# Convolution, mixture-of-experts, latent attention, and gated-recurrence with sparse-attention layers over 256 tokens

A Trainium2 kernel in Tile, and a series of changes to it. Each change is traced through the code, then its result is given.

The kernel keeps the hidden state transposed in `hT` and runs `conv`, `moe(0)`, `mla`, `moe(1)` and `block2` over it, with TensorE matmuls into PSUM banks and ScalarE and VectorE doing the elementwise work. Most weights are streamed from a fixed `plan`: `take` pops the oldest load from `ready` and `ahead` tops `ready` up to `self.depth` with DMAs on the sync queue. Those loads, `hT`, `self.hp`, `xg` and most large activations share the slots of tag `w` in pool `wp`; a slot comes free after its tile's last reader. Each `moe` runs sixteen rounds of four experts through `gate_up` and `down`, gathers a new `xg` in odd rounds but the last, and after round 7 runs the dynamic loop in `overflown` for experts with more than `CAP` tokens. Semaphores and slot waits are generated from the traced accesses, and `in_order` fixes the order on chosen engines.

## The inputs

The reference program's inputs, by name, type and shape:

~~~text
x: float32 [1, 256, 1024]
meta_tokens: float32 [16, 1024]
norm_mix_g: float32 [2, 1024]
norm_ffn_g: float32 [2, 1024]
conv_w_in: float32 [1, 1024, 3072]
conv_w: float32 [1, 3, 1, 1024]
conv_w_out: float32 [1, 1024, 1024]
kv_norm_g: float32 [1024]
w_dkv: float32 [1024, 320]
ckv_norm_g: float32 [256]
w_ukv: float32 [256, 2048]
w_dq: float32 [1, 1024, 384]
cq_norm_g: float32 [1, 384]
w_uq: float32 [1, 384, 1536]
w_o: float32 [1, 1024, 1024]
w_grp: float32 [2, 1024, 8]
w_exp: float32 [2, 1024, 64]
w_gate: float32 [2, 64, 1024, 256]
w_up: float32 [2, 64, 1024, 256]
w_down: float32 [2, 64, 256, 1024]
final_norm_g: float32 [1024]
pre_norm_2: float32 [2, 1024]
post_norm_2: float32 [2, 1024]
w_in_2: float32 [2, 1024, 7704]
hgrn_lb_logits_2: float32 [2, 1024]
hgrn_out_norm_2: float32 [2, 128]
cmp_pos_k_2: float32 [2, 32, 128]
cmp_w1_k_2: float32 [2, 4096, 128]
cmp_b1_k_2: float32 [2, 128]
cmp_w2_k_2: float32 [2, 128, 128]
cmp_pos_v_2: float32 [2, 32, 128]
cmp_w1_v_2: float32 [2, 4096, 128]
cmp_b1_v_2: float32 [2, 128]
cmp_w2_v_2: float32 [2, 128, 128]
w_out_2: float32 [2, 2048, 1024]
~~~

## The kernel

This version passes the check below. Parts that the changes do not touch are left out, as marked.

~~~python
from contextlib import ExitStack, contextmanager
from itertools import chain
import numpy as np
import concourse.bass as bass
import concourse.tile as tile
from concourse import mybir
from concourse.bass import ds
F32 = mybir.dt.float32
BF16 = mybir.dt.bfloat16
F32R = mybir.dt.float32r
I32 = mybir.dt.int32
U32 = mybir.dt.uint32
AF = mybir.ActivationFunctionType
ALU = mybir.AluOpType
AX = mybir.AxisListType
PSUM = bass.MemoryType.PSUM
D = 1024
KT = 8
S = 256
META = 16
T = META + S
TILES = ((0, 16), (16, 128), (144, 128))
NE = 64
FE = 256
CAP = 32
BIG = 512
MAXOV = 16
EPS = 1e-6
NEG = -1e30
WSLOT = KT * T
WBUFS = 19
LEVELS = (64, 32, 16, 8, 4, 2)
SPLITS = (("hq", 1024), ("hf", 1024), ("hi", 1024), ("hz", 1024), ("nq", 1024), ("kc", 256), ("vc", 256),
          ("ks", 256), ("vs", 256), ("kw", 256), ("vw", 256), ("ng", 24), ("nz", 1024))
OFF = {}
_o = 0
for _n, _w in SPLITS:
    OFF[_n] = _o
    _o += _w
def const_arrays():
    f = np.float32
    p = np.arange(128)
    c0, c1, c2 = {}, {}, {}
# ... lines 44 to 48 left out
    c1["iota1"] = np.tile(np.arange(1, CAP + 1)[None], (128, 1))
    c1["emask"] = (p[:, None] // CAP == np.arange(4)[None])
    c1["pcol1"] = p[:, None] + np.ones((1, 1))
    c1["iota64"] = np.tile(np.arange(64)[None], (128, 1))
    c1["thr"] = np.tile(CAP * np.arange(1, 9)[None], (128, 1))
    ev, cv = np.meshgrid(np.arange(64), np.arange(1, 9), indexing="ij")
    c1["ovbase"] = np.tile((ev * BIG + cv * CAP).reshape(1, -1), (128, 1))
# ... lines 56 to 74 left out
    c2["cval"] = np.stack([(p >= 31), np.ones(128)], 1)
    half = 16
    inv = f(500000.0) ** (f(-2.0) * np.arange(half, dtype=f) / f(32))
    for nm, pos in (("b", np.arange(S)), ("c", np.minimum(16 * n + 31, S - 1))):
        ang = (pos.astype(f)[:, None] * inv[None, :]).astype(f)
# ... lines 80 to 100 left out
class Builder:
    def __init__(self, tc, a, out, lays, stop=None, dbg=None):
        self.tc, self.nc, self.a, self.out = tc, tc.nc, a, out
        self.lays = lays
        self.stop, self.dbg = stop, dbg
        self.ev = 0
    def wload(self, src, kt, cols):
        w = self.wp.tile([128, WSLOT], F32, name="w", tag="w")
        v = w[:, :kt * cols].rearrange("p (k c) -> p k c", k=kt)
        self.nc.sync.dma_start(out=v, in_=src.rearrange("(k p) c -> p k c", p=128))
        return v
    def wload_flat(self, src):
        w = self.wp.tile([128, WSLOT], F32, name="w", tag="w")[:, :KT * 256]
        self.nc.sync.dma_start(out=w, in_=src)
        return w
    def wload_four(self, src):
        w = self.wp.tile([128, WSLOT], F32, name="w", tag="w")[:, :KT * 256]
        self.nc.sync.dma_start(out=w.rearrange("p (e k m) -> p e k m", e=4, k=2), in_=src)
        return w
    def half(self, name, dt=F32):
        if name in self.halves:
            return self.halves.pop(name)
        w = self.wp.tile([128, WSLOT], dt, name=name, tag="w")
        self.halves[name] = w[:, 1024:2048]
        return w[:, :1024]
    def slot(self, name, n=T, dt=F32):
        w = self.wp.tile([128, WSLOT], dt, name=name, tag="w")
        return w[:, :KT * n].rearrange("p (k t) -> p k t", k=KT)
    def ahead(self, n):
        while self.plan_i < len(self.plan) and len(self.ready) < n:
            self.ready.append(self.plan[self.plan_i]())
            self.plan_i += 1
    def take(self):
        self.ahead(1)
        w = self.ready.pop(0)
        self.taken += 1
        self.ahead(self.depth)
        return w
    def make_plan(self):
        a, P = self.a, []
        kinds = self.kinds = {}
        def dense(src, c0, n, kind=self.split_w, g=None):
            k = src.shape[0] // 128
            P.append(lambda: self.wload(src[:, c0:c0 + n], k, n))
            kinds[len(P) - 1] = lambda w: kind(w, self.vec[g] if g else None)
        def moe(layer, following):
            for q in range(NE // 4):
                if q == NE // 4 - EARLY:
# ... lines 149 to 166 left out
        def first_mla():
            dense(a["w_dkv"], 0, 256, g="kv")
            dense(a["w_dq"][0], 0, 256, g="mix1")
        moe(0, first_mla)
        dense(a["w_dq"][0], 256, 128, g="mix1")
        dense(a["w_dkv"], 256, 64, self.split_rope, "kv")
        for src, i, n in (("ukv", 0, 1024), ("uq", 0, 384), ("uq", 1, 384), ("uq", 2, 384), ("ukv", 1, 1024), ("uq", 3, 384)):
            if src == "ukv":
                dense(a["w_ukv"], n * i, n, g="ckv")
            else:
                dense(a["w_uq"][0], n * i, n, self.split_heads, "cq0")
        for half in range(2):
            for g in range(2):
                dense(a["w_o"][0, 512 * half:512 * half + 512], 512 * g, 512)
        moe(1, lambda: [dense(a["w_in_2"][0], OFF["hq"] + c, 256) for c in (0, 256)])
        for l in range(2):
            for nm, c0, n in ORDER2[l == 0:]:
# ... lines 184 to 187 left out
                else:
                    for c in range(c0, c0 + n, 256):
                        dense(a["w_in_2"][l], OFF[nm] + c, 256)
            for half in range(2):
                for g in range(4):
                    s = a["w_out_2"][l, 1024 * half:1024 * half + 1024]
                    dense(s, 256 * g, 256)
        self.plan, self.plan_i, self.ready, self.halves = P, 0, [], {}
        self.taken, self.parts = 0, []
        self.depth = DEPTH['conv']
        self.nscr = (1, 6)
    def copy(self, out, in_, eng=None, scale=1.0):
        if eng is None:
            self.ev += 1
            eng = "av"[self.ev % 2]
        if eng == "a":
            f = AF.Copy if isinstance(scale, float) else AF.Identity
            self.nc.scalar.activation(out=out, in_=in_, func=f, scale=scale)
        elif isinstance(scale, float):
            self.nc.vector.tensor_copy(out, in_)
        else:
            self.nc.vector.tensor_scalar(out, in_, scale, None, op0=ALU.mult)
    def mm(self, out, lhsT, rhs, start, stop):
        self.nc.tensor.matmul(out, lhsT, rhs, start=start, stop=stop)
    def bank(self, tag="mm"):
        return self.pp.tile([128, 512], F32, name=tag, tag=tag, bufs=self.banks.get(tag))
    def banked(self, name, **tags):
        self.banks = tags
        return self.tc.tile_pool(name=name, bufs=1, space=PSUM)
# ... lines 217 to 235 left out
    def presplit(self, n):
        while len(self.parts) < n and self.taken in self.kinds:
            f = self.kinds[self.taken]
            self.parts.append(f(self.take()))
    def take_split(self):
        self.presplit(2)
        return self.parts.pop(0)
    def split_w(self, w, g):
        K, n = w.shape[1], w.shape[2]
        return self.split(w, *[t[:, :K * n].rearrange("p (k c) -> p k c", k=K) for t in self.pair()], g)
    def pair(self):
        return [self.wp.tile([128, WSLOT], F32R, name="w" + x, tag="w") for x in "hl"]
    def split_heads(self, w, g):
        pair = [t[:, :3 * 384].rearrange("p (k c) -> p k c", k=3) for t in self.pair()]
        src = w.rearrange("p k (h c) -> p k h c", c=192)
        for lo, hi, o in ((0, 128, slice(0, 256)), (128, 192, slice(256, 384))):
            self.split(src[:, :, :, lo:hi], *[t[:, :, o].rearrange("p k (h c) -> p k h c", h=2) for t in pair], g)
        return pair
    def split_rope(self, w, g):
        pair = [self.half("wk", F32R).rearrange("p (k j c) -> p k j c", k=KT, j=2) for _ in range(2)]
        for k in range(KT):
            self.copy(w[:, k], w[:, k], "a", g[:, k:k + 1])
# ... lines 258 to 260 left out
    def dense(self, out, w, x, ws, xs=slice(None), start=True, stop=True):
        K = w[0].shape[1]
        for k in range(K):
            for a, (l, r) in enumerate(((w[0], x[0]), (w[0], x[1]), (w[1], x[0]))):
                self.mm(out, l[:, k, ws], r[:, k, xs], start and k == a == 0, stop and k == K - 1 and a == 2)
    def split_x(self, name, src, n, g=None, new=None):
        l, h = self.slot(name, n, F32R), self.slot(name + "h", n, F32R)
        for k in range(KT):
            x = src[:, k]
# ... lines 270 to 285 left out
    def total(self, terms, n, tag="mm"):
        ps = self.bank(tag)
        for i, t in enumerate(terms):
            self.mm(ps[:, :n], self.ones, t, i == 0, i == len(terms) - 1)
        return ps[:, :n]
    def column(self, row, tiles, pool, name):
        c = pool.tile([128, len(tiles)], F32, name=name, tag=name)
# ... lines 293 to 298 left out
    def scratch(self, pool):
        def maker(tag, bufs):
            return lambda name, shape: pool.tile(shape, F32, name=name, tag=tag, bufs=bufs)
        return maker("big", self.nscr[0]), maker("small", self.nscr[1])
# ... lines 303 to 315 left out
    def in_order(self, *engines, after=False):
# ... lines 317 to 319 left out
        for e in engines:
            last = [i for i in traced[:n] if i.engine == e.engine][-1:] if after else []
            mine = last + [i for i in traced[n:] if i.engine == e.engine]
            for a, b in zip(mine, mine[1:]):
                self.tc.add_manual_dep(b, a.name, mybir.DependencyInfo(
                    mybir.DependencyClass.NoSync, mybir.DependencyReason.DATA), reason="in_order")
    def exp_ln(self):
        self.tc.keep_in_program_order(self.nc.scalar.preload_act_table_set("natural_log_exp_and_others"))
    def mark(self, label):
        if MARKS is not None:
            MARKS.append((int(self.nc.get_next_instruction_name().split("-")[1]), label))
    def dump(self, name, ap):
        if self.dbg and name in self.dbg:
            self.nc.sync.dma_start(out=self.dbg[name], in_=ap)
    def build(self):
        nc, tc, a = self.nc, self.tc, self.a
        with ExitStack() as st:
# ... lines 337 to 339 left out
            self.wp = st.enter_context(tc.tile_pool(name="wp", bufs=WBUFS))
            with ExitStack() as s1:
                self.start(st, s1)
                self.conv()
                self.dump("h1", self.hT)
                if self.stop == "conv":
                    return
                self.moe(0)
                self.dump("h2", self.hT)
                if self.stop == "moe0":
                    return
                self.mla()
                self.dump("h3", self.hT)
                if self.stop == "mla":
                    return
                self.moe(1)
                self.dump("h4", self.hT)
                if self.stop == "moe1":
                    return
            self.block2()
    def load_consts(self, pool, i):
        c = pool.tile([128, self.a[f"const{i}"].shape[1]], F32, name=f"const{i}")
        self.nc.sync.dma_start(out=c, in_=self.a[f"const{i}"])
        self.c.update({k: c[:, o:o + n] for k, (o, n) in self.lays[i].items()})
    def start(self, st, s1):
        nc, tc, a = self.nc, self.tc, self.a
        self.kp = kp = st.enter_context(tc.tile_pool(name="kp", bufs=1))
        self.cp = cp = s1.enter_context(tc.tile_pool(name="c1", bufs=1))
        self.c, self.vec = {}, {}
        self.mark("load")
        self.exp_ln()
        self.hT = self.slot("hT")
        with self.banked("ldp", mm=4) as self.pp:
            xs = []
            for i, (t0, n) in enumerate(TILES):
                x = self.half("x")
                nc.sync.dma_start(out=x[:n], in_=a["meta_tokens"] if i == 0 else a["x"][0, t0 - META:t0 - META + n])
                xs.append(x[:n])
# ... lines 378 to 380 left out
            self.eps = kp.tile([128, 1], F32, name="eps")
            nc.vector.memset(self.eps, EPS)
            self.three = kp.tile([128, 1], F32, name="three")
            nc.vector.memset(self.three, 1.5)
            self.load_vectors(0, (
                ("mix", a["norm_mix_g"]), ("ffn", a["norm_ffn_g"]), ("conv", a["conv_w"][0, :, 0, :]),
                ("kv", a["kv_norm_g"]), ("fin", a["final_norm_g"]), ("ckv", a["ckv_norm_g"]), ("cq", a["cq_norm_g"])))
            self.ahead(self.depth)
            for k in range(KT):
                p = self.bank()
                for (t0, n), x in zip(TILES, xs):
                    nc.tensor.transpose(p[:, t0:t0 + n], x[:, 128 * k:128 * k + 128], self.ident[:n, :n])
                self.copy(self.hT[:, k], p[:, :T])
    def load_vectors(self, i, table):
        nc = self.nc
        raw = self.cp.tile([128, 128], F32, name=f"raw{i}")
        cols = self.kp.tile([128, 128], F32, name=f"vec{i}")
        o = 0
        for name, v in table:
            L = v.shape[0] if len(v.shape) == 2 else 1
            n = int(np.prod(v.shape)) // 128
            rows = v.rearrange("(k p) -> k p" if len(v.shape) == 1 else "l (k p) -> (l k) p", p=128)
            nc.sync.dma_start(out=raw[o:o + n], in_=rows)
            for l in range(L):
                self.vec[name + (str(l) if len(v.shape) == 2 else "")] = cols[:, o + l * n // L:o + (l + 1) * n // L]
            o += n
        p = self.bank()
        nc.tensor.transpose(p[:, :o], raw[:o], self.ident[:o, :o])
        self.copy(cols[:, :o], p[:, :o])
    def start_more(self):
        nc, a, cp = self.nc, self.a, self.cp
        self.load_vectors(1, (
            ("pre", a["pre_norm_2"]), ("post", a["post_norm_2"]), ("lb", a["hgrn_lb_logits_2"]),
            ("out", a["hgrn_out_norm_2"]), ("b1k", a["cmp_b1_k_2"]), ("b1v", a["cmp_b1_v_2"])))
        self.gpk = []
        for l in range(2):
            self.gpk.append(cp.tile([128, KT], F32, name=f"gpk{l}"))
            nc.sync.dma_start(out=self.gpk[l], in_=a["norm_ffn_g"][l].rearrange("(p k) -> p k", k=KT))
        self.gg = self.kp.tile([128, KT], F32, name="gg")
        nc.vector.tensor_mul(self.gg, self.vec["fin"], self.vec["pre0"])
        self.lower_bounds(self.kp)
        self.load_consts(cp, 1)
        self.ones16 = cp.tile([128, 128], BF16, name="ones16")
        nc.gpsimd.tensor_copy(self.ones16, self.ones)
        self.before16 = cp.tile([128, 128], BF16, name="before16")
        nc.gpsimd.tensor_copy(self.before16, self.c["before"])
    def only2(self, hT):
        nc, tc = self.nc, self.tc
        with ExitStack() as st:
            self.make_plan()
            self.wp = st.enter_context(tc.tile_pool(name="wp", bufs=WBUFS))
# ... lines 432 to 440 left out
    def add_h(self, k, ps, t0=0):
        self.nc.vector.tensor_add(self.hT[:, k, t0:], self.hT[:, k, t0:], ps)
    def conv(self):
        nc, tc, a = self.nc, self.tc, self.a
        V = nc.vector
        self.mark("conv")
        with tc.tile_pool(name="cv", bufs=1) as cp, self.banked("cvp", mm=5, lg=1, tp=2) as self.pp:
            new = self.scratch(cp)[1]
            hn = self.split_x("hn", self.hT, T, self.vec["mix0"], new)
            self.presplit(2)
            cw = [self.vec[f"conv{s}"] for s in range(3)]
            r, r2 = [cp.tile([128, T], F32, name=nm) for nm in ("r", "r2")]
            yh, yl = self.slot("yh", T, F32R), self.slot("yl", T, F32R)
            for g in range(4):
                if g == 1:
                    self.start_more()
                cs = cp.tile([128, 2, T], F32, name="cs", bufs=2)
                z = cp.tile([128, 2, T + 2], F32, name="z", bufs=2)
# ... lines 459 to 490 left out
    def router(self, layer, new, lgt, tpt):
# ... lines 492 to 497 left out
        rt = self.cp.tile([128, KT, 72], F32, name="rt", tag="rt")
        nc.scalar.dma_start(out=rt[:, :, 0:8], in_=a["w_grp"][layer].rearrange("(k p) e -> p k e", p=128))
        nc.scalar.dma_start(out=rt[:, :, 8:72], in_=a["w_exp"][layer].rearrange("(k p) e -> p k e", p=128))
        with self.in_order(V, after=True):
            V.tensor_tensor(out=rt, in0=rt, in1=g[:, :, None].to_broadcast([128, KT, 72]), op=ALU.mult)
        self.hp = [[self.half("hp0" if n < 128 else "hp", F32R).rearrange("t (k p) -> t k p", k=KT) for _ in "hl"]
                   for _, n in self.tiles]
        if b0 == 0:
# ... lines 506 to 525 left out
        lgs = self.cp.tile([72, T], F32, name="lgs", tag="lgs")[:, :nT]
        self.copy(lgs, lg[:72, :nT], "a")
        pl = self.bank(tpt)
        self.L = self.cp.tile([128, 3, 72], F32, name="L", tag="L")
# ... lines 530 to 534 left out
        self.ssum = self.cp.tile([128, 3], F32, name="ssum", tag="ssum")
# ... lines 536 to 544 left out
    def by_tile(self, out, p, n):
        nt, first = len(self.tiles), int(self.b0 == 0)
        if first:
            self.nc.vector.tensor_copy(out[:META, 0], p[:META, 0:n])
        self.nc.vector.tensor_copy(out[:, first:nt], p[:, n * first:n * nt].rearrange("p (i c) -> p i c", c=n))
# ... lines 550 to 560 left out
    def route(self, mp, rp):
        nc, c = self.nc, self.c
        V = nc.vector
        def tl(name, shape, dt=F32):
            p = mp if name in ("cm", "code", "counts", "wt", "g5") else rp
            return p.tile(shape, dt, name=name, tag=name)
# ... lines 567 to 570 left out
    def keep_busy(self, n):
        p = self.bank("idle")
        for i in range(n):
            self.nc.tensor.transpose(p[:, 128 * (i % 4):128 * (i % 4) + 128], self.ident, self.ident)
    def choose(self, mp, tl):
        nc, c = self.nc, self.c
        V = nc.vector
        tiles, b0, nt, nT = self.tiles, self.b0, len(self.tiles), self.nT
        first = int(tiles[0][1] < 128)
        L = self.L[:, :nt]
# ... lines 581 to 589 left out
        V.tensor_copy(gf, gi[:, :, 0:1])
        oh = tl("oh", [128, nt, 8])
        i64 = c["iota64"]
        V.tensor_tensor(out=oh, in0=i64[:, None, 0:8].to_broadcast([128, nt, 8]),
                        in1=gf.to_broadcast([128, nt, 8]), op=ALU.is_equal)
        tmp = tl("tmp8", [128, nt, 8, 8])
        V.tensor_tensor(out=tmp, in0=L[:, :, 8:72].rearrange("p i (g e) -> p i e g", g=8),
                        in1=oh[:, :, None, :].to_broadcast([128, nt, 8, 8]), op=ALU.mult)
        ein = tl("ein", [128, nt, 8])
        V.tensor_reduce(out=ein, in_=tmp, axis=AX.X, op=ALU.add)
# ... lines 600 to 627 left out
    def weigh(self, tl, oh2, asg, cm, L, gm, em):
        nc, c = self.nc, self.c
        V = nc.vector
# ... lines 631 to 670 left out
    def select(self, mp, j):
        nt = len(self.tiles)
        sel = mp.tile([128, nt, 8 * CAP], F32R, name="sel", bufs=2)
# ... lines 674 to 678 left out
    def overflow(self, mp, counts):
        nc, c = self.nc, self.c
        V = nc.vector
        big = self.slot("ovl", 256).rearrange("p k t -> p (k t)")
        fl, rk, scr = [big[:, 512 * i:512 * i + 512] for i in range(3)]
        fl = fl.rearrange("p (e c) -> p e c", e=NE)
        thr = c["thr"][:, None, :].to_broadcast([128, NE, 8])
        V.tensor_tensor(out=fl, in0=counts[:, :, None].to_broadcast([128, NE, 8]), in1=thr, op=ALU.is_gt)
        fl2 = fl.rearrange("p e c -> p (e c)")
        V.tensor_tensor_scan(out=rk, data0=self.ones[:, 0:1].to_broadcast([128, NE * 8]), data1=fl2, initial=0.0,
                             op0=ALU.mult, op1=ALU.add)
        cnt = mp.tile([1, 1], I32, name="cnt")
        V.tensor_copy(cnt, rk[0:1, NE * 8 - 1:NE * 8])
        V.scalar_tensor_tensor(fl2, rk, c["pcol1"], fl2, op0=ALU.is_equal, op1=ALU.mult)
        ov = mp.tile([128, 2], F32, name="ov")
        V.scalar_tensor_tensor(scr, fl2, 1.0, c["ovbase"], op0=ALU.mult, op1=ALU.mult, accum_out=ov[:, 0:1])
        V.scalar_tensor_tensor(scr.rearrange("p (e c) -> p e c", e=NE), fl, 1.0, thr, op0=ALU.mult, op1=ALU.mult,
                               accum_out=ov[:, 1:2])
        V.tensor_sub(ov[:, 1:2], ov[:, 0:1], ov[:, 1:2])
        V.tensor_scalar(ov[:, 1:2], ov[:, 1:2], 1.0 / BIG, None, op0=ALU.mult)
        p = self.bank("pc")
        for j in range(2):
            self.mm(p[:, MAXOV * j:MAXOV * j + MAXOV], ov[:MAXOV, j:j + 1].to_broadcast([MAXOV, 128]),
                    self.ident[:MAXOV, :MAXOV], True, True)
        ovb = mp.tile([128, MAXOV], F32, name="ovb")
        V.tensor_copy(ovb, p[:, :MAXOV])
        ove = mp.tile([1, MAXOV], I32, name="ove")
        V.tensor_copy(ove, p[0:1, MAXOV:2 * MAXOV])
        return cnt, ovb, ove
    def gather(self, sel, nE, tag="pa", eng=None):
        M = CAP * nE
        xg = self.slot("xg", M)
        kb = 2 if nE > 1 else KT
        for k0 in range(0, KT, kb):
            self.gather2(xg, k0, kb, sel, M, tag, eng)
        return xg
# ... lines 715 to 723 left out
    def enter(self, sel, take):
        xg, ws, pg = self.slot("xg", 8 * CAP), take(), self.bank("pg")
        for i in range(KT // 2 + 1):
            if i < KT // 2:
# ... lines 728 to 734 left out
    def gate_up(self, mp, xg, o, rcol, take, nE, pg=None):
        nc = self.nc
        M = CAP * nE
        first = int(pg is not None)
        pg = pg if first else self.bank("pg")
        for j in range(first, 2):
            ws = take()
            for k in range(KT):
                for e in range(nE):
                    r = CAP * e
                    self.mm(pg[r:r + CAP, 256 * j:256 * j + 256], xg[:, k, o + r:o + r + CAP], ws[e][:, 256 * k:256 * k + 256],
                            k == 0, k == KT - 1)
        sg = mp.tile([128, 256], F32, name="sg", tag="sg", bufs=2)
# ... lines 748 to 750 left out
    def down(self, mp, sg, selT, gcol, take, nE, by_expert=False):
        nc = self.nc
        M = CAP * nE
        pt = self.bank("pt")
        for c in range(2):
            nc.tensor.transpose(pt[:, M * c:M * c + M], sg[:M, 128 * c:128 * c + 128], self.ident[:M, :M])
        st = mp.tile([128, 2, 128], F32, name="st", tag="st", bufs=2)
        self.copy(st[:, :, :M], pt[:, :2 * M].rearrange("p (c m) -> p c m", c=2), "v")
        pd = [self.bank("pd") for _ in range(2)]
        ws = take()
        order = [(h, c, e) for h in range(2) for c in range(2) for e in range(nE)]
        if by_expert:
            order.sort(key=lambda x: x[2])
        for h, c, e in order:
            self.mm(pd[h][CAP * e:CAP * e + CAP], st[:, c, CAP * e:CAP * e + CAP], ws[e][:, c, 512 * h:512 * h + 512],
                    c == 0, c == 1)
        if nE > 1:
            oh, ol = [self.half("o", F32R) for _ in "hl"]
        else:
            oh, ol = [self.slot("o1" + x, 128, F32R).rearrange("p k c -> p (k c)") for x in "hl"]
        for h in range(2):
            d = slice(512 * h, 512 * h + 512)
            nc.scalar.activation(out=oh[:M, d], in_=pd[h][:M], func=AF.Identity, scale=gcol[:M])
            nc.vector.scalar_tensor_tensor(ol[:M, d], pd[h][:M], gcol[:M], oh[:M, d].bitcast(F32), op0=ALU.mult, op1=ALU.subtract)
        for k in range(KT):
            p = self.bank("pc")
            for a, o in enumerate((oh, ol)):
                self.mm(p[:, :self.nT], o[:M, 128 * k:128 * k + 128], selT, a == 0, a == 1)
            self.add_h(k, p[:, :self.nT], self.b0)
    def moe(self, layer):
        self.mark(f"route{layer}")
        self.depth = DEPTH["moe"] + layer
        self.ahead(self.depth)
        nc, tc, c = self.nc, self.tc, self.c
        V = nc.vector
        with tc.tile_pool(name="mo", bufs=1) as mp:
            NQ = NE // 4
            four = lambda: [self.take() for _ in range(4)]
            with ExitStack() as st:
                with tc.tile_pool(name="rt", bufs=1) as rp:
                    with self.banked("mop", mm=6, idle=1) as self.pp:
                        sel, weigh = self.route(mp, rp)
                    self.mark(f"experts{layer}")
                    self.pp = st.enter_context(self.banked("moq", pa=2, pg=1, pt=1, pd=2, pc=2))
                    self.depth = DEPTH["experts"]
                    with self.in_order(nc.tensor, after=True):
                        xg, pg = self.enter(sel, four)
                    with self.in_order(V, after=True):
                        code, counts = weigh()
                mq = st.enter_context(tc.tile_pool(name="me", bufs=1))
                with self.in_order(nc.scalar, V, after=True):
                    to = self.slots4(mq, sel, 0)
                for q in range(NQ):
                    last = q == NQ - 1
                    if last:
                        self.depth = DEPTH["over"]
                    with self.in_order(nc.scalar, V, after=True):
                        if q % 2 and not last:
                            sel = self.select(mp, (q + 1) // 2)
                        if not last:
                            nto = self.slots4(mq, sel, q + 1)
                        sg = self.gate_up(mq, xg, 128 * (q % 2), to[2], four, 4, None if q else pg)
                        if last:
                            self.exp_ln()
                        if q % 2 and not last:
                            xg = self.gather(sel, 8)
                        self.down(mq, sg, *to[:2], four, 4, last)
                        to = nto
                    if q == NQ - EARLY - 1:
                        self.presplit(2)
                    if q == 1:
                        over = self.overflow(mq, counts)
                    if q == NQ // 2 - 1:
                        self.mark(f"over{layer}")
                        self.overflown(mq, layer, code, over)
                        self.mark(f"experts{layer}b")
    def to_slots(self, mp, sel, m, weigh, cols):
        nc, n = self.nc, self.nT
        p = self.bank("pt")
        for i, (t0, nt) in enumerate(self.tiles):
            o = t0 - self.b0
            nc.tensor.transpose(p[:m, o:o + nt], sel[:nt, i].bitcast(F32), self.ident[:nt, :nt])
        weigh(p[:m, T:T + cols])
        s = mp.tile([128, n], F32R, name="selT", bufs=2)
        self.copy(s[:m], p[:m, :n], "a")
        return s[:m], p[:m, T:T + cols]
    def slots4(self, mp, sel, q):
        V = self.nc.vector
        sel = sel[:, :, 128 * (q % 2):128 * (q % 2) + 128]
        def weigh(out):
            for i, (t0, n) in enumerate(self.tiles):
                self.mm(out, sel[:n, i].bitcast(F32), self.g5[:n, i, q], i == 0, i == len(self.tiles) - 1)
        s, w = self.to_slots(mp, sel, 128, weigh, 5)
        g = mp.tile([128, 6], F32, name="gcol", bufs=3)
# ... lines 845 to 847 left out
    def overflown(self, mp, layer, code, over):
        nc, tc, c = self.nc, self.tc, self.c
        V = nc.vector
        cnt, ovb, ove = over
        nt = len(self.tiles)
        n = nc.values_load(cnt[0:1, 0:1], min_val=0, max_val=MAXOV)
        with tc.For_i(0, n, 1) as it:
            e = nc.sync.value_load(ove[0:1, ds(it, 1)], min_val=0, max_val=NE - 1)
            base = mp.tile([128, 1], F32, name="base")
            V.tensor_copy(base, ovb[:, ds(it, 1)])
            sel = mp.tile([128, nt, CAP], F32R, name="selo")
            V.tensor_tensor(out=sel, in0=self.cm[:, :, 0:CAP], in1=self.cm[:, :, 0:CAP], op=ALU.not_equal)
            parts = [mp.tile([128, nt, CAP], F32, name=f"selo{j}") for j in (1, 2)]
            for i, (t0, m) in enumerate(self.tiles):
                for j, s in enumerate(parts):
                    V.tensor_scalar(s[:m, i], c["iota1"][:m], base[:m], code[:m, i, j:j + 1],
                                    op0=ALU.add, op1=ALU.is_equal)
                V.tensor_add(sel[:m, i], parts[0][:m, i], parts[1][:m, i])
            a = self.a
            names = iter(("w_gate", "w_up"))
            gu = lambda: [self.wload_flat(a[next(names)][layer, ds(e, 1)].rearrange("o (p k) m -> p (o k m)", p=128))]
            dn = lambda: [self.wload(a["w_down"][layer, ds(e, 1)].rearrange("o f d -> (o f) d"), 2, D)]
            def weigh(out):
                for i, (t0, m) in enumerate(self.tiles):
                    for j, s in enumerate(parts):
                        self.mm(out[:, 0:1], s[:m, i], self.wt[:m, i, j:j + 1], i == j == 0, i == nt - 1 and j == 1)
                for i, (t0, m) in enumerate(self.tiles):
                    self.mm(out[:, 1:2], sel[:m, i].bitcast(F32), self.wt[:m, i, 2:3], i == 0, i == nt - 1)
            selT, w = self.to_slots(mp, sel, CAP, weigh, 2)
            g = mp.tile([128, 2], F32, name="gcolo")
            V.tensor_copy(g[:CAP], w)
            sg = self.gate_up(mp, self.gather(sel, 1), 0, g[:, 1:2], gu, 1)
            self.down(mp, sg, selT, g[:, 0:1], dn, 1)
    def mla(self):
        nc, tc, c = self.nc, self.tc, self.c
        V = nc.vector
        self.mark("mla")
        self.depth = DEPTH["mla"]
        self.nscr = (1, 6)
        with tc.tile_pool(name="ml", bufs=1) as mp, self.banked("mlp", mm=2, A=3, T=2, O=1) as self.pp:
# ... lines 888 to 892 left out
            row = lambda nm: mp.tile([128, T], F32, name=nm)
            r, r2 = row("r"), row("r2")
            c128 = lambda m: slice(128 * m, 128 * m + 128)
            def latent(name, hl, K, cols, t0=0):
                h, l = hl[:, 0], hl[:, 1]
                n = T - t0
                terms, m = [], 0
# ... lines 900 to 916 left out
                return (h, l), f
            two = lambda name, K, n=T: self.slot(name, n, F32R)[:, :2 * K].rearrange("p (i k) t -> p i k t", i=2)
            ckv, rk = latent("ckv", two("ckv", 2), 2, (2,))
            cq, rq = latent("cq", two("cq", 3, S), 3, (2, 1), META)
# ... lines 921 to 923 left out
            kr = mp.tile([128, 1, T], F32, name="kr")
            V.tensor_mul(kr[:, 0], p[:, :T], r)
            self.rope_a(mp, kr, 1, 0)
            rkc = self.column(rk, TILES, mp, "rkc")
            kn = self.slot("kn")
            v = [mp.tile([16, D], F32, name="v0")] + [self.half("v") for _ in range(2)]
            qn = self.slot("qn", S)
            qr = mp.tile([128, 4, S], F32, name="qr")
            oT = self.slot("oT", S, F32R)
            oh = self.slot("oh", S, F32R)
            self.mark("mla_attn")
            def ukv(g):
# ... lines 936 to 949 left out
            def uq(g):
# ... lines 951 to 957 left out
                yield
            def wo(half):
                for c in range(2):
                    w = self.take_split()
                    for j in range(4):
                        p = self.bank()
                        self.dense(p[:, :S], w, [t[:, 4 * half:4 * half + 4] for t in (oh, oT)], c128(j))
                        self.add_h(4 * c + j, p[:, :S], META)
                        yield
# ... lines 967 to 977 left out
            def attend(h, prs):
                ptA, ptB = self.bank("T"), self.bank("T")
                for i, (t0, n) in enumerate(TILES[1:]):
                    pr, sm = prs[i]
                    rc = mp.tile([128, 1], F32, name="rc", bufs=4)
# ... lines 983 to 990 left out
                sB = mp.tile([128, 384], F32, name="sB", bufs=2)
# ... lines 992 to 994 left out
            def pv(h, sA, sB):
# ... lines 996 to 999 left out
                self.mm(po[:, 128:S], v[2][:, hs], sB[:, 256:], False, True)
                nc.scalar.activation(out=oh[:, h], in_=po[:, :S], func=AF.Copy)
                V.tensor_tensor(out=oT[:, h], in0=po[:, :S], in1=oh[:, h].bitcast(F32), op=ALU.subtract)
            for g in (ukv(0), uq(0)):
                for _ in g:
# ... lines 1005 to 1031 left out
    def softmax(self, mp, s, mask, sc, n, m):
# ... lines 1033 to 1035 left out
        mx = mp.tile([128, 1], F32, name="sm_m", tag="sm_m", bufs=6)
# ... lines 1037 to 1039 left out
        sm = mp.tile([128, 1], F32, name="sm_s", tag="sm_s", bufs=6)
# ... lines 1041 to 1052 left out
    def act_tile(self, name):
        return self.slot(name, S)
    def scaled(self, out, p, r):
        self.nc.vector.tensor_tensor(out=out, in0=p, in1=r[:, None, :].to_broadcast(list(p.shape)), op=ALU.mult)
# ... lines 1057 to 1072 left out
    def block2(self):
        nc, tc, a = self.nc, self.tc, self.a
        with ExitStack() as st:
            cp = self.bp = st.enter_context(tc.tile_pool(name="c2", bufs=1))
# ... lines 1077 to 1080 left out
    def lower_bounds(self, cp):
        nc, V = self.nc, self.nc.vector
        t = lambda n: cp.tile([128, KT], F32, name=n)
# ... lines 1084 to 1107 left out
    def layer2(self, l):
        nc, tc, a, c = self.nc, self.tc, self.a, self.c
        V = nc.vector
        self.depth = DEPTH["b2"]
        with tc.tile_pool(name="b2", bufs=1) as mp, self.banked("b2p", mm=2, A=3, T=2, O=1) as self.pp:
            tl = lambda n, sh, **k: mp.tile(sh, F32, name=n, tag=n, **k)
# ... lines 1114 to 1187 left out
            def run(*gens):
                for g in gens:
                    for _ in g:
                        pass
            def weave(main, fill, n=1):
                for _ in main:
                    for _ in range(n):
                        next(fill, None)
            def by_tokens(out, p):
                for b in range(2):
                    self.copy(out[:, b], p[:, b], None, rc[:, b:b + 1])
            pf = lambda o: self.proj_f(512, lambda m, p: forget(m + o, p))
            pq = lambda o: self.proj_f(512, lambda m, p: self.scaled(q[:, m + o:m + o + 2], p, R))
            hi = self.act_tile("hi").rearrange("p k t -> p (k t)").rearrange("p (b c) -> p b c", b=2)
            oh = self.act_tile("oh")
            first = self.proj_f(512, lambda m, p: self.copy(q[:, m:m + 2], p))
            next(first)
# ... lines 1205 to 1213 left out
            fill = chain(pf(4), pq(4), self.proj_t(1024, lambda o, p: by_tokens(hi[:, :, o:o + 256], p)))
            weave(self.hgrn(mp, 0, lf, kk, q, hi, oh, gout), fill)
            run(fill)
            if l == 0:
# ... lines 1218 to 1221 left out
            kcat = tl("kcat", [128, 2, 528])
            kv4 = self.slot("kv4", 256)
            vs, vw, *kc = [kv4[:, 2 * i:2 * i + 2] for i in range(4)]
            vcmp = tl("vcmp", [16, 2, 128])
# ... lines 1226 to 1230 left out
            def turned(out, p):
                t = big("ropeb", [32, 2, S])
                V.stream_shuffle(out=t, in_=p[:32], mask=[(i + 16) % 32 for i in range(32)])
                self.scaled(out, p, rcos)
                V.tensor_tensor(out=t, in0=t, in1=bc(rsin, S), op=ALU.mult)
                V.tensor_add(out[:32], out[:32], t)
# ... lines 1237 to 1252 left out
            def gates():
                with self.in_order(nc.scalar, V, after=True):
                    w = self.split(wng, *[mp.tile([128, KT, 24], F32R, name="wng" + x) for x in "hl"])
# ... lines 1256 to 1276 left out
            def mixed():
                for s in (d, g, d, ck, g, d, ck, d, g, ck, cv, d, ck, cv, d, cv, d, cv):
                    next(s, None)
                    if s is d:
                        yield
            fill = mixed()
            weave(self.hgrn(mp, 1, lf, kk, q, hi, oh, gout), fill)
            run(fill)
            self.mark(f"cmp{l}")
# ... lines 1286 to 1290 left out
            def gate_h():
                zsh, zsl = self.slot("zsh", S, F32R), self.slot("zsl", S, F32R)
                for z in (zh, zn):
                    nc.scalar.activation(out=z, in_=z, func=AF.Silu)
                self.exp_ln()
                for k in range(KT):
                    V.tensor_mul(zh[:, k], zh[:, k], oh[:, k])
                    self.split(zh[:, k], zsh[:, k], zsl[:, k])
                yield from out_half((zsh, zsl), lambda g, p: self.copy(y[g], p))
# ... lines 1300 to 1312 left out
            self.mark(f"out{l}")
            znh, znl = self.slot("znh", S, F32R), self.slot("znl", S, F32R)
            for k in range(KT):
                V.tensor_mul(zn[:, k], zn[:, k], on[:, k])
                self.split(zn[:, k], znh[:, k], znl[:, k])
            if l == 0:
# ... lines 1319 to 1324 left out
                def add(g, p):
                    V.tensor_add(y[g], y[g], p)
                    for k in (2 * g, 2 * g + 1):
                        nc.scalar.activation(out=yg[:, k], in_=yf[:, k], func=AF.Identity, scale=gy[:, k:k + 1])
                run(out_half((znh, znl), add))
                r = self.rsqrt(small, self.total(self.sumsq(small, yf, S), S), D, self.bp.tile([128, S], F32, name="rpost"))
                self.parted = xg, yg, yf, r
                return
            grow = self.half("grow")
            for h in range(2):
                p = self.bank("A")
# ... lines 1336 to 1362 left out
    def rope_b(self, mp, x, cos, sin, n, m):
        V = self.nc.vector
# ... lines 1365 to 1369 left out
    def compress(self, mp, kv, cw):
# ... lines 1371 to 1374 left out
        posT = mp.tile([128, 32], F32, name="posT", tag="posT", bufs=2)
        self.copy(posT, p[:, :32])
        F = self.half("F").rearrange("p (l g n) -> p l g n", l=32, g=2)
# ... lines 1378 to 1391 left out
        part = mp.tile([128, 128], F32, name="cpart", tag="cpart", bufs=2)
# ... lines 1393 to 1395 left out
        nb = mp.tile([128, 1], F32, name="nb1", tag="nb1", bufs=2)
        V.tensor_scalar(nb, b1, -1.0, None, op0=ALU.mult)
        e = mp.tile([128, 32], F32, name="ce", tag="ce", bufs=2)
        nc.scalar.activation(out=e, in_=ps[:, :32], func=AF.Exp, scale=-1.0, bias=nb)
        V.tensor_scalar(e, e, 1.0, None, op0=ALU.add)
        V.reciprocal(out=e, in_=e)
        V.scalar_tensor_tensor(e, ps[:, :32], b1, e, op0=ALU.add, op1=ALU.mult)
        self.cmp_out = e
        yield
    def hgrn(self, mp, g, lf, kk, q, hi, z, gout):
        nc, V, c = self.nc, self.nc.vector, self.c
        tl = lambda n, sh, **k: mp.tile(sh, F32, name=n, tag=n, **k)
        hs = slice(4 * g, 4 * g + 4)
        kg, qg, lg = kk[:, hs], q[:, hs], lf[:, hs]
        b = lg.rearrange("p h t -> p (h t)")
        for h in range(4):
            V.tensor_tensor_scan(out=lg[:, h], data0=c["reset"], data1=lg[:, h], initial=0.0, op0=ALU.mult, op1=ALU.add)
        AT = tl("AT", [128, 3, 4, 128])
        blocks = lambda x: [x[:, :, 128:256], x[:, :, 0:128]]
        fl = lambda x: x.rearrange("p h t -> p (h t)")
        K0, K1 = [self.half("qk").rearrange("p (h t) -> p h t", h=4) for _ in range(2)]
        nc.scalar.activation(out=fl(K0), in_=fl(kg), func=AF.Exp, scale=-1.0)
        V.tensor_tensor(out=fl(kg), in0=fl(kg), in1=b, op=ALU.add)
        k1, b1 = fl(K1), b.rearrange("p (n u) -> p n u", u=2)
        V.tensor_tensor(out=k1[:, 0::2], in0=b1[:, :, 1], in1=fl(kg)[:, 0::2], op=ALU.subtract)
        nc.scalar.activation(out=k1[:, 0::2], in_=k1[:, 0::2], func=AF.Exp)
        nc.scalar.activation(out=k1[:, 1::2], in_=fl(K0)[:, 1::2], func=AF.Copy)
        for i, (ke, ko, qq) in enumerate(zip(blocks(K0), blocks(K1), blocks(qg))):
            p = self.bank("A")
            for h in range(4):
                for u, k in enumerate((ke, ko)):
                    self.mm(p[:, 128 * h + 64 * u:128 * h + 64 * u + 64], k[:, h], qq[:, h, u::2], True, True)
            V.tensor_tensor(out=AT[:, i], in0=p.rearrange("p (h u n) -> p h n u", h=4, u=2),
                            in1=c["lm1"].rearrange("p (n u) -> p n u", u=2)[:, None].to_broadcast([128, 4, 64, 2]), op=ALU.mult)
        def scale(L):
            E = self.half("qk")
# ... lines 1432 to 1455 left out
        for L, L2 in zip(levels, levels[1:] + (None,)):
            QK, nxt = nxt, L2 and scale(L2)
            p = self.bank("A")
            if L == 128:
                for h in range(4):
                    self.mm(p[:, 128 * h:128 * h + 128], QK[:, h, 0:128], QK[:, h, 128:256], True, True)
                self.copy(AT[:, 2], p.rearrange("p (h t) -> p h t", h=4))
            else:
                for i, x in enumerate(blocks(QK)):
# ... lines 1465 to 1467 left out
                lm = c[f"lm{L}"].bitcast(I32).rearrange("p (n l) -> p n l", l=L)[:, None]
                V.copy_predicated(out=AT[:, 0:2].rearrange("p i h (n u l) -> p (i h) n u l", u=2, l=L)[:, :, :, 1],
                                  mask=lm.to_broadcast([128, 8, 64 // L, L]), data=p.rearrange("p (a n l) -> p a n l", a=8, l=L))
            yield
        for hp in range(2):
            po = self.bank("T")
            for j in range(2):
                h = 2 * hp + j
                vv = slice(128 * (4 * g + h), 128 * (4 * g + h) + 128)
                o = po[:, S * j:S * j + S]
                self.mm(o.rearrange("p (a t) -> p a t", a=2), hi[:, 0, vv], AT[:, 1:3, h], True, False)
                self.mm(o[:, 128:], hi[:, 1, vv], AT[:, 0, h], False, True)
            sq = self.scratch(mp)[0]("osq", [128, 2 * S])
            nc.scalar.activation(out=sq, in_=po, func=AF.Square)
# ... lines 1482 to 1492 left out
    def nsa(self, mp, nq, kcat, vcmp, vs, vw, ga, on):
        nc, V, c = self.nc, self.nc.vector, self.c
        tl = lambda n, sh, **k: mp.tile(sh, F32, name=n, tag=n, **k)
        big, small = self.scratch(mp)
        sc = 128 ** -0.5
        def scores(h):
            g, out = h // 4, []
            sm, mx = tl("nsm", [128, 2, 3], bufs=2), tl("nmx", [128, 2, 3], bufs=2)
            for b in range(2):
# ... lines 1502 to 1508 left out
                P = []
# ... lines 1510 to 1550 left out
        yield
        for h in range(8):
            nxt = scores(h + 1) if h < 7 else None
            yield
            t = attend(h, pr)
            yield
            pv(h, *t)
            pr = nxt
ORDER2 = (("hq", 0, 512), ("hf", 0, 512), ("hf", 512, 512), ("hq", 512, 512), ("hi", 0, 1024), ("kc", 0, 256), ("vc", 0, 256),
          ("ks", 0, 256), ("cmpk", 0, 0), ("kw", 0, 256), ("vs", 0, 256), ("cmpv", 0, 0), ("vw", 0, 256),
          ("nq", 0, 1024), ("hz", 0, 1024), ("nz", 0, 1024))
EARLY = 2
DEPTH = {"conv": 5, "over": 7, "moe": 14, "experts": 8, "mla": 3, "b2": 2}
MANUAL = False
MARKS = None
INS = ['x', 'meta_tokens', 'norm_mix_g', 'norm_ffn_g', 'conv_w_in', 'conv_w', 'conv_w_out', 'kv_norm_g', 'w_dkv',
       'ckv_norm_g', 'w_ukv', 'w_dq', 'cq_norm_g', 'w_uq', 'w_o', 'w_grp', 'w_exp', 'w_gate', 'w_up', 'w_down',
       'final_norm_g', 'pre_norm_2', 'post_norm_2', 'w_in_2', 'hgrn_lb_logits_2', 'hgrn_out_norm_2',
       'cmp_pos_k_2', 'cmp_w1_k_2', 'cmp_b1_k_2', 'cmp_w2_k_2', 'cmp_pos_v_2', 'cmp_w1_v_2', 'cmp_b1_v_2',
       'cmp_w2_v_2', 'w_out_2']
def kernel(**inputs):
    import concourse.bacc as _bacc
    import concourse.tile as _tile
    from concourse.bass_utils import run_bass_kernel_spmd as _run
    tables = const_arrays()
# ... lines 1576 to 1579 left out
    for n, v in host.items():
        arrays[f"in_{n}_dram"] = v
        aps[n] = nc.dram_tensor(f"in_{n}_dram", v.shape, mybir.dt.from_np(v.dtype), kind="ExternalInput").ap()
    out = nc.dram_tensor("out_0_dram", (S, D), F32, kind="ExternalOutput").ap()
# ... lines 1584 to 1588 left out
~~~

## The check

Each version is built for the chip and then run in the instruction-level simulator with its race detector on. The run must end, and the outputs must be finite and agree with the reference within bounds. A version can fail by a data race (a PSUM bank conflict among them), a semaphore race, a deadlock, NaN or inf, wrong values, a read of memory that it has not written, or a refusal by the build. The simulator fills memory that was never written with NaN and refuses most reads of bytes that still belong to an earlier tile. Tile gives a tile its slot at its first write; tiles of one tag take their slots in the order in which the code first writes them, while other ready work may be reordered; a deadlock over slots is found when the kernel is built.

## Change 1, to the kernel above

This one passes the check and is taken as given; some later changes start from it.

~~~diff
--- before.py
+++ after.py
@@ -28,7 +28,7 @@
 EPS = 1e-6
 NEG = -1e30
 WSLOT = KT * T
-WBUFS = 19
+WBUFS = 20
 LEVELS = (64, 32, 16, 8, 4, 2)
 SPLITS = (("hq", 1024), ("hf", 1024), ("hi", 1024), ("hz", 1024), ("nq", 1024), ("kc", 256), ("vc", 256),
           ("ks", 256), ("vs", 256), ("kw", 256), ("vw", 256), ("ng", 24), ("nz", 1024))
@@ -393,7 +393,7 @@
                 self.copy(self.hT[:, k], p[:, :T])
     def load_vectors(self, i, table):
         nc = self.nc
-        raw = self.cp.tile([128, 128], F32, name=f"raw{i}")
+        raw = self.cp.tile([128, 128], F32, name="raw", tag="raw")
         cols = self.kp.tile([128, 128], F32, name=f"vec{i}")
         o = 0
         for name, v in table:
@@ -820,9 +820,12 @@
                         self.presplit(2)
                     if q == 1:
                         over = self.overflow(mq, counts)
+                    if q == NQ // 2 - 2:
+                        self.depth = DEPTH["mid"]
                     if q == NQ // 2 - 1:
                         self.mark(f"over{layer}")
                         self.overflown(mq, layer, code, over)
+                        self.depth = DEPTH["experts"]
                         self.mark(f"experts{layer}b")
     def to_slots(self, mp, sel, m, weigh, cols):
         nc, n = self.nc, self.nT
@@ -1410,7 +1413,7 @@
         b = lg.rearrange("p h t -> p (h t)")
         for h in range(4):
             V.tensor_tensor_scan(out=lg[:, h], data0=c["reset"], data1=lg[:, h], initial=0.0, op0=ALU.mult, op1=ALU.add)
-        AT = tl("AT", [128, 3, 4, 128])
+        AT = self.wp.tile([128, WSLOT], F32, name="AT", tag="w")[:, :1536].rearrange("p (i h t) -> p i h t", i=3, h=4)
         blocks = lambda x: [x[:, :, 128:256], x[:, :, 0:128]]
         fl = lambda x: x.rearrange("p h t -> p (h t)")
         K0, K1 = [self.half("qk").rearrange("p (h t) -> p h t", h=4) for _ in range(2)]
@@ -1560,7 +1563,7 @@
           ("ks", 0, 256), ("cmpk", 0, 0), ("kw", 0, 256), ("vs", 0, 256), ("cmpv", 0, 0), ("vw", 0, 256),
           ("nq", 0, 1024), ("hz", 0, 1024), ("nz", 0, 1024))
 EARLY = 2
-DEPTH = {"conv": 5, "over": 7, "moe": 14, "experts": 8, "mla": 3, "b2": 2}
+DEPTH = {"conv": 5, "over": 7, "moe": 14, "experts": 8, "mid": 8, "mla": 3, "b2": 2}
 MANUAL = False
 MARKS = None
 INS = ['x', 'meta_tokens', 'norm_mix_g', 'norm_ffn_g', 'conv_w_in', 'conv_w', 'conv_w_out', 'kv_norm_g', 'w_dkv',
~~~

## Change 2, on top of change 1

~~~diff
--- before.py
+++ after.py
@@ -764,10 +764,7 @@
         for h, c, e in order:
             self.mm(pd[h][CAP * e:CAP * e + CAP], st[:, c, CAP * e:CAP * e + CAP], ws[e][:, c, 512 * h:512 * h + 512],
                     c == 0, c == 1)
-        if nE > 1:
-            oh, ol = [self.half("o", F32R) for _ in "hl"]
-        else:
-            oh, ol = [self.slot("o1" + x, 128, F32R).rearrange("p k c -> p (k c)") for x in "hl"]
+        oh, ol = [self.half("o" if nE > 1 else "o1", F32R) for _ in "hl"]
         for h in range(2):
             d = slice(512 * h, 512 * h + 512)
             nc.scalar.activation(out=oh[:M, d], in_=pd[h][:M], func=AF.Identity, scale=gcol[:M])
@@ -1563,7 +1560,7 @@
           ("ks", 0, 256), ("cmpk", 0, 0), ("kw", 0, 256), ("vs", 0, 256), ("cmpv", 0, 0), ("vw", 0, 256),
           ("nq", 0, 1024), ("hz", 0, 1024), ("nz", 0, 1024))
 EARLY = 2
-DEPTH = {"conv": 5, "over": 7, "moe": 14, "experts": 8, "mid": 8, "mla": 3, "b2": 2}
+DEPTH = {"conv": 5, "over": 7, "moe": 14, "experts": 8, "mid": 10, "mla": 3, "b2": 2}
 MANUAL = False
 MARKS = None
 INS = ['x', 'meta_tokens', 'norm_mix_g', 'norm_ffn_g', 'conv_w_in', 'conv_w', 'conv_w_out', 'kv_norm_g', 'w_dkv',
~~~

The change lets the one-expert call of `down` take `oh` and `ol` as two halves of one `o1` slot, and raises `DEPTH["mid"]` from 8 to 10. Two things are to be checked: whether each `o1` pair is handed out and used up within one pass of the `For_i` body, and whether that body's `w` tiles fit beside the ten prefetched loads and the other live slots.

`half` makes a slot on the first call for a name, stores columns 1024 to 2047 in `self.halves`, and pops them on the second call. The list `for _ in "hl"` makes both calls inside one `down`, so no `o1` half stays behind for another pass. Each half is 1024 columns, which is what `d` covers for `h` = 0 and 1, and the slot has 2176. The activation writes `oh` and VectorE writes `ol` in disjoint columns, and the last readers are the matmuls into `pc`, still inside the body.

The body now uses five `w` tiles: `xg`, gate, up, down weights and `o1`. After round 7 the live slots are `hT`, three for `self.hp`, the round's `xg` and ten loads, 15 of 20, so exactly five are free when the loop, scheduled as one unit, has to start. Round 7's `ws` and `o` tiles have their last readers ahead of the loop and come free without it. In that round's `gate_up` the extra loads and the new `xg` wait for slots of gate and up tiles, whose matmuls read the old `xg`. Within its `down`, 15 plus four `ws` plus `o` make 20. Layer 1 needs no more.

Verdict: it passes the check.

Result: the version passed the check.

## Change 3, on top of change 1

~~~diff
--- before.py
+++ after.py
@@ -1563,7 +1563,7 @@
           ("ks", 0, 256), ("cmpk", 0, 0), ("kw", 0, 256), ("vs", 0, 256), ("cmpv", 0, 0), ("vw", 0, 256),
           ("nq", 0, 1024), ("hz", 0, 1024), ("nz", 0, 1024))
 EARLY = 2
-DEPTH = {"conv": 5, "over": 7, "moe": 14, "experts": 8, "mid": 8, "mla": 3, "b2": 2}
+DEPTH = {"conv": 5, "over": 7, "moe": 14, "experts": 8, "mid": 9, "mla": 3, "b2": 2}
 MANUAL = False
 MARKS = None
 INS = ['x', 'meta_tokens', 'norm_mix_g', 'norm_ffn_g', 'conv_w_in', 'conv_w', 'conv_w_out', 'kv_norm_g', 'w_dkv',
~~~

The change raises `DEPTH["mid"]` from 8 to 9, so that one more weight tile is loaded ahead before `overflown`. Two things are to be checked: whether the round before `overflown` can place its new `xg` and `o` halves behind the extra load, and whether the `w` tiles of the `For_i` body, `o1h` and `o1l` included, fit in the slots that the nine loads and other live tiles leave.

In round 7, `gate_up` takes four gate and four up tiles while `ready` is topped up to nine. With `hT`, three slots of `self.hp` and the old `xg` that asks for 22 slots, so the last loads wait for gate tiles. Those are released by matmuls that read only the old `xg` and weights already loaded. The new `xg` comes next in tag order and finds the slots of the finished gate and up tiles. In `down` the count is `hT` 1, `self.hp` 3, `xg` 1, `ws` 4 and `ready` 9, which is 18, and the `o` halves take the nineteenth.

When `overflown` starts, `ws` and `o` have had their last readers, so 14 slots stay held: 1 + 3 + 1 + 9. The body makes `xg`, two `wload_flat` tiles, one `wload` tile, `o1h` and `o1l`, six in all. The loop is scheduled as one unit and needs all six at its start; 20 less 14 is six. Layer 1 has the same depth and at most the same `self.hp`, so it fits too.

Verdict: it passes the check.

Result: the version passed the check.

## Change 4, on top of change 3

~~~diff
--- before.py
+++ after.py
@@ -1563,7 +1563,7 @@
           ("ks", 0, 256), ("cmpk", 0, 0), ("kw", 0, 256), ("vs", 0, 256), ("cmpv", 0, 0), ("vw", 0, 256),
           ("nq", 0, 1024), ("hz", 0, 1024), ("nz", 0, 1024))
 EARLY = 2
-DEPTH = {"conv": 5, "over": 7, "moe": 14, "experts": 8, "mid": 9, "mla": 3, "b2": 2}
+DEPTH = {"conv": 5, "over": 7, "moe": 15, "experts": 8, "mid": 8, "mla": 3, "b2": 2}
 MANUAL = False
 MARKS = None
 INS = ['x', 'meta_tokens', 'norm_mix_g', 'norm_ffn_g', 'conv_w_in', 'conv_w', 'conv_w_out', 'kv_norm_g', 'w_dkv',
~~~

The change sets `DEPTH["mid"]` back from 9 to 8 and raises `DEPTH["moe"]` from 14 to 15, which `moe` uses as 15 and then 16 for its two layers. Two things are to be checked: whether in each layer `xg` in `enter` gets a slot beside `hT`, `self.hp` and the prefetched weights, and whether the earlier loads find slots that the phase before each `moe` releases without waiting on them.

In layer 0 `hT` holds one slot, `self.hp` three (two halves for each of three token tiles) and the loads 15. That is 19, and `xg` takes the twentieth. `self.depth` is `DEPTH["experts"]`, 8, when `enter` takes four tiles, so eleven remain in `ready` and no load is added. Layer 1 has 16 loads but fewer token tiles. The code serves a `b0` other than 0 (`if b0 == 0:`, `int(self.b0 == 0)`); layer 0 keeps the meta tile because `two("ckv", 2)` spans all `T` columns, and `mla` adds to `hT` only from `META` on. Two `hp` slots then give 1 + 2 + 16 + 1, again 20.

`self.ahead(self.depth)` in `moe` is traced after all of `conv` or `mla`, so its loads stand behind that phase's tiles in tag order. Tiles such as `yh`, `yl`, `kn`, `qn`, `oT` and `oh` are read only by earlier instructions, none of which needs a new load. Their slots come free, and the loads follow.

Verdict: it passes the check.

Result: the version passed the check.

## Change 5, on top of change 1

~~~diff
--- before.py
+++ after.py
@@ -1563,7 +1563,7 @@
           ("ks", 0, 256), ("cmpk", 0, 0), ("kw", 0, 256), ("vs", 0, 256), ("cmpv", 0, 0), ("vw", 0, 256),
           ("nq", 0, 1024), ("hz", 0, 1024), ("nz", 0, 1024))
 EARLY = 2
-DEPTH = {"conv": 5, "over": 7, "moe": 14, "experts": 8, "mid": 8, "mla": 3, "b2": 2}
+DEPTH = {"conv": 5, "over": 7, "moe": 14, "experts": 8, "mid": 11, "mla": 3, "b2": 2}
 MANUAL = False
 MARKS = None
 INS = ['x', 'meta_tokens', 'norm_mix_g', 'norm_ffn_g', 'conv_w_in', 'conv_w', 'conv_w_out', 'kv_norm_g', 'w_dkv',
~~~

The change raises `DEPTH["mid"]` from 8 to 11, so that up to eleven weight tiles stand in `ready` when `overflown` begins. Two things are to be checked: whether the loads issued during the preceding round's `down` can wait for its `ws` slots without blocking the `o` halves, and whether the `For_i` body's `w` tiles fit in the slots left by `hT`, `self.hp`, `xg` and the eleven loads.

In round 7's `down`, `ws = take()` tops `ready` up to eleven before the `o` halves are made. `hT`, three slots of `self.hp`, the new `xg`, four `ws` and eleven loads fill all 20 slots, so `o` has to wait. The matmuls into `pd` read only `st` and `ws`, though, and stand before the first write of `oh`. They finish, the four `ws` slots come free, and `o` gets one. This place holds.

At the loop the held slots are 1 + 3 + 1 + 11, which is 16 of 20. The body of `overflown` makes `xg`, two `wload_flat` tiles, one `wload` tile, `o1h` and `o1l`: six. The loop is scheduled as one unit and needs six free slots to start; four are free.

The eleven loads have their readers in round 8 and the held `xg` in rounds 8 and 9, behind the loop. `self.hp` feeds later gathers and `hT` the later `add_h` calls. Each waits for the loop to pass, and the loop waits for two of them, so its `xg` never gets a slot.

Verdict: it deadlocks.

Result: the version deadlocked.

~~~text
DeadlockException: Deadlock detected!
Tile xg_3320 (needed by I-3267, BassTileLoopBlock from kernel.py::857) is waiting for a slot of tag 'w' of pool 'wp' (bufs=20); only 16 of that tag's slots are held (by hT_65, hp0_1089, hp_1090, hp_1091, w_3043, w_3045, w_3047, w_3081, w_3083, w_3085, w_3087, w_3192, w_3194, w_3196, w_3198, xg_3124), but this control-flow block can't start until as many are free as its body uses.
If the tiles on a line above must be live at the same time, raise bufs= for their tag or give some of them another tag.
  line 1587, in kernel: with _tile.TileContext(nc) as tc:
~~~

## Change 6, on top of change 1

~~~diff
--- before.py
+++ after.py
@@ -1563,7 +1563,7 @@
           ("ks", 0, 256), ("cmpk", 0, 0), ("kw", 0, 256), ("vs", 0, 256), ("cmpv", 0, 0), ("vw", 0, 256),
           ("nq", 0, 1024), ("hz", 0, 1024), ("nz", 0, 1024))
 EARLY = 2
-DEPTH = {"conv": 5, "over": 7, "moe": 14, "experts": 8, "mid": 8, "mla": 3, "b2": 2}
+DEPTH = {"conv": 5, "over": 7, "moe": 16, "experts": 8, "mid": 12, "mla": 3, "b2": 2}
 MANUAL = False
 MARKS = None
 INS = ['x', 'meta_tokens', 'norm_mix_g', 'norm_ffn_g', 'conv_w_in', 'conv_w', 'conv_w_out', 'kv_norm_g', 'w_dkv',
~~~

The change raises `DEPTH["moe"]` from 14 to 16, giving 16 and 17 in the two layers, and `DEPTH["mid"]` from 8 to 12. Two things are to be checked: whether `xg` in `enter` can get a slot beside `hT`, `self.hp` and the prefetched weights before any weight is released, and whether the `w` tiles of the `For_i` body in `overflown` fit beside twelve loads.

In layer 0, `self.ahead(self.depth)` brings the loads in `ready` to 16, in front of the `xg` of `enter`. `hT` holds one slot and `self.hp` three, two halves for each of three token tiles. 1 + 3 + 16 is 20, the whole of `wp`. `enter` then makes `xg`, the twenty-first tile, which is first written by the copies of the gather.

No slot can come free. A weight tile is released by its matmuls, and the gate matmuls take `xg` as their stationary operand, as in `self.mm(pg[r:r + CAP, ...], xg[:, k, ...], ...)`. `gather` is handed no tile but `sel`, so the rows it selects come from `self.hp`, which later rounds need again; `hT` lives on in `add_h`. `xg` waits for a weight's slot, that weight waits for its matmul, and the matmul waits for `xg`.

The second place is also broken: twelve loads with `hT`, `self.hp` and `xg` hold 17 slots and leave three for a body of six. It stands behind round 7, so the wait in `enter` is met first.

Verdict: it deadlocks.

Result: the version deadlocked.

~~~text
DeadlockException: Deadlock detected!
Tile xg_1560 (needed by I-1575, InstActivation from kernel.py::205) is waiting for a slot of tag 'w' of pool 'wp' (bufs=20); all of that tag's slots are held by hT_65, hp0_1089, hp_1090, hp_1091, w_1052, w_1127, w_1209, w_1392, w_1394, w_1396, w_1398, w_1400, w_1402, w_1404, w_1406, w_1408, w_1410, w_1412, w_922, w_989.
If the tiles on a line above must be live at the same time, raise bufs= for their tag or give some of them another tag.
  line 1587, in kernel: with _tile.TileContext(nc) as tc:
~~~
